# A change to a kernel

A Trainium2 kernel in raw Bass. Each change is traced through the code before it is run; then its result is given, and at the end why.

## The inputs

From the reference program:

~~~python
D_MODEL = 1024
BATCH = 1
SEQ = 128
DEPTH = 1
DEC_BATCH = 1
DEC_SEQ = 512
PAST_LEN = 128
GRID_W = 64
D_MIX = D_MODEL
D_RWKV = D_MIX // 2
D_HYENA = D_MIX - D_RWKV
RWKV_HEAD = 64
RWKV_HEADS = D_RWKV // RWKV_HEAD
DECAY_LORA = 64
ICLR_LORA = 64
GATE_LORA = 128
HYENA_ORDER = 2
FILTER_BANDS = 8
FILTER_EMB = 1 + 2 * FILTER_BANDS
FILTER_HIDDEN = 64
DECAY_TARGET = 1e-2
FAST_DECAY_PCT = 0.3
SLOW_DECAY_PCT = 1.5
N_KEYS = 128
N_EXPERTS = N_KEYS * N_KEYS
PEER_HEADS = 8
PEER_TOPK = 16
PEER_DKEY = 256
PEER_HALF = PEER_DKEY // 2
PEER_CHUNK = 128
D_IN = 3 * D_RWKV + 3 * D_HYENA
EPS = 1e-6
GN_EPS = 64e-5
kernel_name = 'hymba_rwkv7_hyena_peer_diffusion_step'
~~~

The reference program's inputs, by name, type and shape:

~~~text
x_prompt: float32 [1, 128, 1024]
x_sample: float32 [1, 512, 1024]
state_rwkv: float32 [1, 1, 2, 8, 64, 64]
c: float32 [1, 1024]
c_ctx: float32 [1024]
w_ada: float32 [1, 1024, 6144]
b_ada: float32 [1, 6144]
norm_mix: float32 [1, 1024]
norm_ffn: float32 [1, 1024]
w_in: float32 [1, 1024, 3072]
conv_w: float32 [1, 3, 3072]
w_out: float32 [1, 1024, 1024]
rwkv_w0: float32 [1, 2, 512]
rwkv_w1: float32 [1, 2, 1024, 64]
rwkv_w2: float32 [1, 2, 64, 512]
rwkv_a0: float32 [1, 2, 512]
rwkv_a1: float32 [1, 2, 1024, 64]
rwkv_a2: float32 [1, 2, 64, 512]
rwkv_g1: float32 [1, 1024, 128]
rwkv_g2: float32 [1, 128, 512]
rwkv_k_k: float32 [1, 512]
rwkv_k_a: float32 [1, 512]
rwkv_r_k: float32 [1, 2, 8, 64]
rwkv_ln_w: float32 [1, 512]
rwkv_ln_b: float32 [1, 512]
hy_f_w1: float32 [1, 17, 64]
hy_f_b1: float32 [1, 64]
hy_f_w2: float32 [1, 64, 64]
hy_f_b2: float32 [1, 64]
hy_freq: float32 [1, 2, 64]
hy_f_w3: float32 [1, 64, 2048]
hy_bias: float32 [1, 2, 512]
hy_norm: float32 [1, 512]
peer_wq: float32 [1, 1024, 2048]
peer_keys: float32 [1, 2, 8, 128, 128]
peer_u: float32 [1, 16384, 1024]
peer_v: float32 [1, 16384, 1024]
final_norm: float32 [1024]
~~~

## The kernel

This version passes the check below. Parts that the changes do not touch are left out, as marked.

~~~python
import math
from contextlib import ExitStack
import numpy as np
import concourse.bass as bass
from concourse import mybir
F32 = mybir.dt.float32
U32 = mybir.dt.uint32
ALU = mybir.AluOpType
ACT = mybir.ActivationFunctionType
AX = mybir.AxisListType
P = 128
D = 1024
KD = D // P
LC, LL = 128, 512
T = LC + LL
NT = T // P
NLT = LL // P
HD, HEADS = 64, 8
DR = HD * HEADS
PAIRS = DR // P
CH = 64
GRID = 64
NIN = 6 * DR // P
CONVROW = 80
LEVELS = 6
EXPH, TOPK, NKEY = 8, 16, 128
SLOTS = EXPH * TOPK
EPS, GN_EPS = 1e-6, 64e-5
SQD = math.exp(-0.5)
WBUF = 3
SB = 53200
RWLOADS = 15
UNITS = [(0, 0), (0, 1)] + [u for i in range(NLT) for u in ((1 + i, 0), (NLT - i, 1))]
class Own:
    def __init__(self, eng, chain):
        self.eng, self.chain, self.count, self.last, self.offset, self.passed = eng, chain, {}, None, 0, None
    def do(self, ins, sem=None):
        sem = sem or self.chain
        ins.then_inc(sem, 1)
        self.count[id(sem)] = self.count.get(id(sem), 0) + 1
        self.last = (sem, self.count[id(sem)])
    def settle(self):
        if isinstance(self.offset, int):
            self.eng.wait_ge(self.last[0], self.last[1] + self.offset)
        else:
            self.eng.wait_ge(self.last[0], self.last[1] + self.offset)
            self.eng.sem_inc(self.passed, 1)
RING = 8
GT, ND = 3, 256
ETILES = 128
UB, VB, SBUFS, GRP = 3, 2, 4, 8
QI = 32
GROUPS = ND // GRP
NPART = NKEY // QI
ROWS = (GT - 1) * 2 * SLOTS
CR = 4
def rows_by(i):
    return max(0, min(ROWS, (i - 5) * ROWS // (ETILES - 8)))
def groups_by(i):
    return min(NPART * GROUPS, GROUPS + GROUPS * (i // QI) + min(GROUPS, (i % QI + 1) * 8 // 7))
ROUTE_STEPS = {1: (0, 5), 2: (40, 52)}
FIN_ORDER = (0, 1, 3, 4, 2)
OUT_ORDER = [(t, j) for j in range(2) for t in range(1, NT)]
UNIT_ROWS = {l: 1 for l in range(12)} | {12: 1, 13: 1, 14: 1, 15: 1}
ROUND = 1.5 * 2.0 ** 23
TWO_PI = (6.28125, 2 * math.pi - 6.28125)
PI_IN = 3.1415925
PREP_PE = (1, 3, 7, 8, 9, 10, 11)
PREP_ACT = {0: 1, 1: 1, 4: 1, 5: 2, 6: 1, 8: 1, 9: 2, 10: 1}
PREP_DVE = {0: 2, 3: 2, 4: 3, 5: 2, 6: 1}
def weight_chunks():
    order = [("ada", j) for j in range(4)]
    for j in range(6):
        order += [("in", j)] + [("ada", 4 + 2 * j + i) for i in range(2) if j < 4]
    return order + [("out", j) for j in range(2)] + [("wq", j) for j in range(4)]
def program(nc, a, outs):
    y_prompt, y_sample, new_state = outs
    WCH = weight_chunks()
    slot_of = {w: n % WBUF for n, w in enumerate(WCH)}
    turn_of = {w: n // WBUF for n, w in enumerate(WCH)}
    with ExitStack() as ctx:
        def sem(name):
            return ctx.enter_context(nc.semaphore(name))
        arena = ctx.enter_context(nc.sbuf_tensor("arena", [P, SB], F32))
        ps = ctx.enter_context(nc.psum_tensor("ps", [P, 8, 512], F32))
        def at(off, *shape):
            n = int(np.prod(shape))
            v = arena[:, off:off + n]
            if len(shape) == 2:
                v = v.rearrange("p (a b) -> p a b", b=shape[1])
            elif len(shape) == 3:
                v = v.rearrange("p (a b c) -> p a b c", b=shape[1], c=shape[2])
            elif len(shape) == 4:
                v = v.rearrange("p (a b c d) -> p a b c d", b=shape[1], c=shape[2], d=shape[3])
            return v
        class Region:
            def __init__(self, start, end):
                self.at_, self.end = start, end
            def __call__(self, *shape):
                v = at(self.at_, *shape)
                self.at_ += int(np.prod(shape))
                assert self.at_ <= self.end, (self.at_, self.end)
                return v
# ... lines 104 to 108 left out
        colsB = keep(P)
        csil = keep(2, KD)
        mod = keep(48, 2)
        amp = keep(KD, 2)
        stat = keep(64)
        hv = keep(NT, 3, DR)
        epsc = keep(4)
        w_end = keep.at_
        rw = Region(w_end, SB)
        rkv = rw(NT, 3, DR)
        KK = rw(NT, DR)
        Y = rw(NT, DR)
        yT = at(rw.at_ - 2 * NT * DR, 2, 4, T)
        bon = rw(NT, HEADS)
        tanhT, aloT, gateT = rw(T), rw(T), rw(T)
        vec = {n: rw(DR) for n in ("k_k", "k_a", "ln_w", "ln_b")}
        vec.update({n: rw(2, DR) for n in ("w0", "a0", "r_k")})
        lora1 = at(rw.at_ - 5 * 2 * DR, KD, 3 * P)
        ada_row = at(rw.at_, 2, 512)
        sil = at(rw.at_ + 2 * 512, KD, 32)
        fold = at(rw.at_ + 2 * 512 + KD * 32, 2)
        sc = Region(rw.at_, SB)
        hT_at = hT.offset
        zz = sc(PAIRS, 4, 2, CH)
        two = Region(hv.offset + 3 * DR, hv.offset + NT * 3 * DR)
        tt2 = [sc(PAIRS, 4, P), two(PAIRS, 4, P)]
        wsg, av, pi_, pinv, pex = (sc(DR) for _ in range(5))
        kd2, bt2 = ([sc(DR), two(DR)] for _ in range(2))
        qT = sc(PAIRS, P)
        sc_end = sc.at_
        gblk = sc(2, PAIRS, P)
        hc = sc(2, PAIRS, P)
        st2 = [sc(2, PAIRS, P), two(2, PAIRS, P)]
        lm = two(HEADS, 4, CH)
        sn = sc(2, PAIRS, P)
        pc2 = [sc(PAIRS, 2), sc(PAIRS, 2)]
        hn = sc(4 * HEADS)
        tri = sc(2, 2, P)
        tot = sc(2)
        lmask = sc(2, 3, CH)
        i64 = sc(HD)
        hid = sc(T)
        iota_c = sc(TOPK)
        w2, a2 = (at(hT_at + i * DR, DR) for i in range(2))
        hx = Region(x.offset, x.offset + NT * D)
        fw3_c = hx(4 * DR)
        win_c = hx(DR)
        fctx, ictx = hx(2, P), hx(2, P)
        fw1, fw2 = hx(HD), hx(HD)
        hbias_c = hx(2 * DR)[0:1, :]
        zT = hx(T)
        hs = Region(rw.at_, sc_end)
        harg = hs(3, T)
        gf_c = hs(2, 2, DR)
        yf_c = hs(2, DR)
        htmp_c = hs(2, DR)
        hnorm_c = hs(DR)
        wc = [at(x.offset, KD, 512), at(hT_at + D, KD, 512)]
        xc = at(x.offset + 4 * D, D)
        g2_c = rkv[:, 0, 0, :]
        cs_ = Region(rw.at_, sc_end)
        keyT_c = cs_(2 * EXPH, NKEY)
        keyN_c = cs_(2 * EXPH, NKEY)
# ... lines 172 to 179 left out
        ids_c = ids_c.bitcast(U32)
        sv_c = at(KK.offset, 2 * EXPH, TOPK)
        si_c = at(KK.offset + 2 * EXPH * TOPK, 2 * EXPH, TOPK).bitcast(U32)
        rt = Region(hT_at + D, hT_at + KD * T)
        ts_c, tp_c, ti_c, tj_c = (rt(EXPH, TOPK) for _ in range(4))
# ... lines 185 to 229 left out
        iota16 = tk(TOPK)
# ... lines 231 to 258 left out
        def S(name):
            if name not in s:
                s[name] = sem(name)
            return s[name]
# ... lines 263 to 271 left out
        spill = nc.dram_tensor("x_spill", (P, NT, D), F32, kind="Internal").ap()
        hv_away = nc.dram_tensor("hv_away", (P, NLT, 3, DR), F32, kind="Internal").ap()
        wl = [sem(f"w_loaded{i}") for i in range(WBUF)]
        def w_free(eng, w):
            kind, j = w
            eng.wait_ge(*{"ada": (S("ada_mm"), j + 1), "in": (S("in_mm"), 4 * j + 4),
                          "out": (S("out_mm"), NLT * (j + 1)), "wq": (S("q_mm"), 2 * EXPH + 4 * j + 4)}[kind])
        def w_wait(eng, w):
            eng.wait_ge(wl[slot_of[w]], 16 * (turn_of[w] + 1))
        block = ctx.enter_context(nc.Block())
        @block.sync
        def _(sp):
            sp.dma_start(x[:, 0, :], a["x_prompt"][0]).then_inc(S("ld_x"), 16)
            sp.dma_start(cols, a["rows"][0:128, :]).then_inc(S("ld_small"), 16)
            sp.dma_start(colsB, a["rows"][128:256, :]).then_inc(S("ld_small"), 16)
            sp.dma_start(ident, a["ident"]).then_inc(S("ld_small"), 16)
            sp.dma_start(fold, a["fold"]).then_inc(S("ld_small"), 16)
            sp.dma_start(x[:, 1:NT, :], a["x_sample"][0].rearrange("(t p) d -> p t d", p=P)).then_inc(S("ld_x"), 16)
            src = {"ada": a["w_ada"], "in": a["w_in"], "out": a["w_out"], "wq": a["peer_wq"]}
            for n, (kind, j) in enumerate(WCH):
# ... lines 292 to 295 left out
                        sp.dma_start(lora1[:, :, 64 * d:64 * d + 64], a["rwkv_w1"][0, d].rearrange("(k p) n -> p k n", p=P)).then_inc(S("ld_lora"), 16)
                        sp.dma_start(lora1[:, :, 192 - 64 * d:256 - 64 * d], a["rwkv_a1"][0, d].rearrange("(k p) n -> p k n", p=P)).then_inc(S("ld_lora"), 16)
                    sp.dma_start(lora1[:, :, 256:384], a["rwkv_g1"][0].rearrange("(k p) n -> p k n", p=P)).then_inc(S("ld_lora"), 16)
                if n == 6:
                    sp.wait_ge(S("xn_ok"), 1)
                    for dst, srcv in ((win_c, a["window"][:, 0, :]), (zT[0:17, :], a["zT"]), (fw1[0:17, :], a["hy_f_w1"][0]), (fw2[0:64, :], a["hy_f_w2"][0]),
                                      (fw3_c[0:64, :], a["hy_f_w3"][0]), (fctx, a["fctx"]), (ictx, a["ictx"]),
                                      (hbias_c, a["hy_bias"][0].rearrange("o n -> (o n)").unsqueeze(0))):
                        sp.dma_start(dst, srcv).then_inc(S("ld_hc"), 16)
                if n >= WBUF and n < 18:
                    w_free(sp, WCH[n - WBUF])
                w = src[kind][0, :, 512 * j:512 * j + 512].rearrange("(k p) n -> p k n", p=P)
                sp.dma_start(ring[n % WBUF], w).then_inc(wl[n % WBUF], 16)
            def load_wc(buf, w, j):
                sp.dma_start(wc[buf], w[0, :, 512 * j:512 * j + 512].rearrange("(k p) n -> p k n", p=P)).then_inc(cw[buf], 16)
            sp.wait_ge(S("u_ok"), 6 * NT)
            sp.dma_start(hv_away, hv[:, 1:NT, :, :]).then_inc(S("hv_out"), 16)
            sp.wait_ge(S("ada_T"), 12)
            sp.dma_start(hnorm_c, a["hy_norm"][0].partition_broadcast(P)).then_inc(S("ld_hn"), 16)
            sp.wait_ge(S("lora_mm"), 3)
            ld = S("ld_rw")
            sp.dma_start(iota_c, a["iota16"]).then_inc(ld, 16)
            for nm in ("k_k", "k_a", "ln_w", "ln_b"):
                sp.dma_start(vec[nm], a["rwkv_" + nm][0].partition_broadcast(P)).then_inc(ld, 16)
            for nm in ("w0", "a0"):
                sp.dma_start(vec[nm], a["rwkv_" + nm][0].partition_broadcast(P)).then_inc(ld, 16)
            sp.dma_start(vec["r_k"], a["rwkv_r_k"][0].rearrange("d h j -> d (h j)").partition_broadcast(P)).then_inc(ld, 16)
            sp.dma_start(w2, a["rwkv_w2"][0].rearrange("d k n -> (d k) n")).then_inc(ld, 16)
            for d in range(2):
                sp.dma_start(a2[64 - 64 * d:128 - 64 * d, :], a["rwkv_a2"][0, d]).then_inc(ld, 16)
            sp.dma_start(tri, a["tri"]).then_inc(ld, 16)
            sp.dma_start(tot, a["tot"]).then_inc(ld, 16)
            sp.dma_start(lmask, a["lmask"]).then_inc(ld, 16)
            sp.dma_start(i64, a["i64"]).then_inc(ld, 16)
            sp.wait_ge(S("sn_zero"), 1)
            for d in range(2):
                for h in range(HEADS):
                    i, p = h % 2, h // 2
                    sp.dma_start(sn[64 * i:64 * i + 64, d, p, 64 * i:64 * i + 64], a["state_rwkv"][0, 0, d, h]).then_inc(S("sn_in"), 16)
            load_wc(1, a["w_out"], 1)
            sp.wait_ge(S("yb_ok"), 1)
            load_wc(0, a["w_out"], 0)
            sp.dma_start(xc, a["x_prompt"][0]).then_inc(S("ld_xc"), 16)
            sp.wait_ge(S("sn_ok"), 1)
            for d in range(2):
                for h in range(HEADS):
                    i, p = h % 2, h // 2
                    sp.dma_start(new_state[0, 0, d, h], sn[64 * i:64 * i + 64, d, p, 64 * i:64 * i + 64]).then_inc(S("out_state"), 16)
            sp.wait_ge(S("unit_ok"), 2)
# ... lines 345 to 361 left out
            def load_w(n):
                kind, j = WCH[n]
                sp.dma_start(ring[n % WBUF], src[kind][0, :, 512 * j:512 * j + 512].rearrange("(k p) n -> p k n", p=P)).then_inc(wl[n % WBUF], 16)
# ... lines 365 to 370 left out
            sp.dma_start(itab, a["itab"]).then_inc(S("ld_tab"), 16)
            sp.dma_start(hnorm, a["hy_norm"][0].partition_broadcast(P)).then_inc(S("ld_hn"), 16)
            sp.wait_ge(S("hu_mm"), 2 + 2 * NLT)
            load_w(19)
# ... lines 375 to 379 left out
            sp.dma_start(keyN, a["peer_keys"][0].rearrange("e h k d -> k (e h) d")).then_inc(S("ld_key"), 16)
            sp.dma_start(iota16, a["iota16"]).then_inc(S("ld_io"), 16)
            w_free(sp, WCH[18])
            load_w(21)
# ... lines 384 to 389 left out
            def load_u(i):
                sp.dma_start(us[i % UB], a["uT"][i].rearrange("p (k e) -> p k e", e=P)).then_inc(u_here[i % UB], 16)
            def load_v(i):
                sp.dma_start(vs[i % VB], a["peer_v"][0, P * i:P * i + P, :]).then_inc(v_here[i % VB], 16)
# ... lines 394 to 412 left out
            sp.dma_start(xr, spill).then_inc(S("ld_xr"), 16)
            sp.dma_start(fnorm, a["final_norm"].partition_broadcast(P)).then_inc(S("ld_xr"), 16)
            for n, t in enumerate(FIN_ORDER):
                sp.wait_ge(S("y_ok"), n + 1)
                dst = y_prompt[0] if t == 0 else y_sample[0, P * (t - 1):P * t, :]
                sp.dma_start(dst, yo[:, t, :]).then_inc(S("out_state"), 16)
            sp.wait_ge(S("out_state"), 16 * (16 + NT))
        @block.tensor
        def _(pe):
            pe.wait_ge(S("ld_small"), 64)
            pe.transpose(ps[:, 0, 0:P], cols, ident)
            pe.transpose(ps[:, 0, P:2 * P], colsB, ident).then_inc(S("rows_T"), 1)
            def ada(j):
                w_wait(pe, ("ada", j))
                if j >= 2:
                    pe.wait_ge(S("mod_ok"), j - 1)
                for k in range(KD):
                    r = slice(32 * (k % 4), 32 * (k % 4) + 32)
                    m = pe.matmul(ps[r, 6 + j % 2, :], sil[:, k, :], ring[slot_of["ada", j]][:, k, :], start=(k < 4), stop=(k >= 4),
                                  tile_position=(0, 32 * (k % 4)))
                m.then_inc(S("ada_mm"), 1)
            def ada_cols(j):
                pe.wait_ge(S("ada_row"), j + 1)
                for f in range(4):
                    m = pe.matmul(ps[:, 6 + j % 2, 2 * f:2 * f + 2], ada_row[:, j % 2, P * f:P * f + P], fold, start=True, stop=True)
                m.then_inc(S("ada_T"), 1)
# ... lines 439 to 444 left out
            def norm_T(first):
                pe.wait_ge(S("xn_ok"), first + 1)
                for k in range(KD):
                    n = first * KD + k
                    if n >= 3:
                        pe.wait_ge(S("hT_ok"), n - 2)
                    for t in range(NLT):
                        pe.transpose(ps[:, k % 3, P * t:P * t + P], xn[:, 1 + t, P * k:P * k + P], ident)
                    pe.transpose(ps[:, 3 + k % 3, 0:P], xn[:, 0, P * k:P * k + P], ident).then_inc(S("xT_mm"), 1)
            norm_T(0)
            pe.wait_ge(S("hT_ok"), KD)
            def to_rows(c):
                pe.wait_ge(S("conv_ok"), 4 * c + 4)
                for t in range(NT):
                    i = NT * c + t
                    if i >= 2:
                        pe.wait_ge(S("u_ok"), i - 1)
                    for f in range(4):
                        m = pe.transpose(ps[:, 4 + i % 2, P * f:P * f + P], yT[:, c % 2, f, P * t:P * t + P], ident)
                    m.then_inc(S("uT_mm"), 1)
            for n in range(NIN):
# ... lines 466 to 473 left out
                for k in range(KD):
                    m = pe.matmul(ps[:, 2 + n % 2, 0:LC], w[:, k, P * f:P * f + P], hT[:, k, 0:LC], start=(k == 0), stop=(k == KD - 1))
                m.then_inc(S("in_mm"), 1)
                if f == 3 and c < 4:
                    ada(4 + 2 * c)
# ... lines 479 to 485 left out
            def lora(i, bl, bc):
                for k in range(KD):
                    pe.matmul(ps[:, bl, :], lora1[:, k, P * i:P * i + P], hT[:, k, LC:T], start=(k == 0), stop=(k == KD - 1))
                for k in range(KD):
                    m = pe.matmul(ps[:, bc, 0:LC], lora1[:, k, P * i:P * i + P], hT[:, k, 0:LC], start=(k == 0), stop=(k == KD - 1))
                m.then_inc(S("lora_mm"), 1)
            def filter_c(o):
                for e in range(2):
                    q = slice(DR * (2 * o + e), DR * (2 * o + e) + DR)
                    m = pe.matmul(ps[:, 6 + e, :], hid[0:HD, LL:T], fw3_c[0:HD, q], start=True, stop=True)
                m.then_inc(S("hf_mm"), 1)
            def spectrum_c(v):
                for e in range(2):
                    m = pe.matmul(ps[:, 6 + e, :], fctx[:, e, :], v[e], start=True, stop=True)
                return m
            pe.wait_ge(S("ld_hc"), 8 * 16)
            pe.wait_ge(S("mod_ok"), 12)
            pe.matmul(ps[0:HD, 6, :], fw1[0:17, :], zT[0:17, 0:LL], start=True, stop=True)
            pe.matmul(ps[0:HD, 7, 0:LC], fw1[0:17, :], zT[0:17, LL:T], start=True, stop=True).then_inc(S("hid_mm"), 1)
            pe.wait_ge(S("ld_lora"), 80)
            pe.wait_ge(S("conv_ok"), NIN)
            lora(0, 0, 2)
            pe.wait_ge(S("sin_ok"), 1)
# ... lines 509 to 522 left out
            for o in range(2):
# ... lines 524 to 529 left out
                m.then_inc(S("hi_mm"), 1)
            pe.wait_ge(S("ld_rw"), 16 * RWLOADS)
            pe.wait_ge(S("lora_ok"), 3)
            pe.wait_ge(S("hz_ok"), 2)
            pe.wait_ge(S("ld_rw"), 16 * RWLOADS)
            pe.wait_ge(S("lora_ok"), 3)
            pe.wait_ge(S("sn_in"), 16 * 16)
            for e in range(2):
# ... lines 538 to 541 left out
            def prepare(n):
# ... lines 543 to 550 left out
                pe.matmul(ps[:, 0, :], tri[:, d, 0, :], wsg, start=True, stop=True)
                pe.matmul(ps[:, 7, :], tri[:, d, 1, :], wsg, start=True, stop=True).then_inc(S("r_cum"), 1)
                yield
                pe.wait_ge(S("r_exp"), 4 * n + 3)
# ... lines 555 to 583 left out
            def spread(src_col, c, bank):
                for k in range(KD):
                    m = pe.matmul(ps[:, bank + k // 4, P * (k % 4):P * (k % 4) + P],
                                  mod[:, src_col + k, c:c + 1].to_broadcast([P, P]), ident, start=True, stop=True)
                return m
# ... lines 589 to 619 left out
                def scores_c(n):
                    pe.wait_ge(S("q_ok"), n + 1)
                    if n >= 2:
                        pe.wait_ge(S("sc_ok"), n - 1)
                    pe.matmul(ps[:, 4 + n % 2, 0:NKEY], qbuf_c[:, n % 2, :], keyT_c[:, n, :], start=True, stop=True).then_inc(S("sc_mm"), 1)
# ... lines 625 to 641 left out
            def begin(n):
                first = prepare(n)
                for _ in range(7):
                    next(first)
                products(n, 0)
                products(n, 1)
# ... lines 648 to 745 left out
            def mix_T(which, ok):
                for k in range(4):
                    if k == 0:
                        pe.wait_ge(ok, NT)
                    if k >= 2:
                        pe.wait_ge(S("mix_ok"), 4 * which + k - 1)
                    elif which:
                        pe.wait_ge(S("mix_ok"), 4)
                    for t in range(1, NT):
                        v = hv[:, t, 0, P * k:P * k + P] if which else Y[:, t, P * k:P * k + P]
                        m = pe.transpose(ps[:, 2 + k % 2, P * (t - 1):P * t], v, ident)
                    m.then_inc(S("yb_T" if which else "ya_T"), 1)
# ... lines 758 to 848 left out
            def scores(n):
                pe.wait_ge(S("q_ok"), 2 * EXPH + n + 1)
                if n >= 1:
                    pe.wait_ge(S("sc_ok"), 2 * EXPH + n)
                for t in range(NLT):
                    m = pe.matmul(ps[:, 6, P * t:P * t + P], qbuf[:, n % 2, P * t:P * t + P], keyT[:, n, :], start=True, stop=True)
                m.then_inc(S("sc_mm"), 1)
# ... lines 856 to 867 left out
            def hidden(i):
                pe.wait_ge(u_here[i % UB], 16 * (i // UB + 1))
                if i >= 2:
                    pe.wait_ge(S("gel_ok"), i - 1)
                for k in range(KD):
                    m = pe.matmul(ps[:, 4 + i % 2, 0:ND], us[i % UB][:, k, :], hTd[:, k, :], start=(k == 0), stop=(k == KD - 1))
                m.then_inc(S("s_mm"), 1)
            def back(i):
                pe.wait_ge(v_here[i % VB], 16 * (i // VB + 1))
                pe.wait_ge(S("a_ok"), i + 1)
                for r in range(2):
                    for c in range(2):
                        m = pe.matmul(ps[:, 2 * r + c, :], sgel[:, i % SBUFS, P * r:P * r + P], vs[i % VB][:, 512 * c:512 * c + 512],
                                      start=(i == 0), stop=(i == ETILES - 1))
                m.then_inc(S("v_mm"), 1)
            def gate_group(g):
                pe.wait_ge(S("one_ok"), g + 1)
                if g >= 2:
                    pe.wait_ge(S("g_ev"), g - 1)
                for c in range(GRP):
                    for k in range(3):
                        m = pe.matmul(ps[:, 6 + g % 2, QI * c:QI * c + QI], one_j[:, g % 2, :, c], one_i[g % 2][:, k, :, c],
                                      start=(k == 0), stop=(k == 2))
                m.then_inc(S("one_mm"), 1)
# ... lines 892 to 915 left out
        def _(act):
            own = Own(act, S("act_ch"))
            A = act.activation
            act.wait_ge(S("cols_ok"), 1)
            own.do(A(csil[:, :, :].rearrange("p a b -> p (a b)"), cols[:, 48:64], ACT.Sigmoid), S("sig_c"))
            def norm_sq(first):
                for t in range(NT):
                    own.do(A(xn[:, t, :], x[:, t, :], ACT.Square, accum_out=stat[:, t:t + 1]), S("sq_ok"))
                act.wait_ge(S("sq_mean"), first + 1)
                own.do(A(stat[:, 16:16 + NT], stat[:, 8:8 + NT], ACT.Sqrt), S("root_ok"))
            act.wait_ge(S("ld_x"), 32)
            norm_sq(0)
            def norm_mod(first, shift):
                act.wait_ge(S("amp_ok"), first + 1)
                for k in range(KD):
                    act.wait_ge(S("xT_mm"), first * KD + k + 1)
                    A(hT[:, k, LC:T], ps[:, k % 3, :], ACT.Identity, bias=mod[:, shift + k, 1:2], scale=amp[:, k, 1:2])
                    own.do(A(hT[:, k, 0:LC], ps[:, 3 + k % 3, 0:P], ACT.Identity, bias=mod[:, shift + k, 0:1],
                             scale=amp[:, k, 0:1]), S("hT_ok"))
            def ada_out(j):
                act.wait_ge(S("ada_mm"), j + 1)
                if j >= 2:
                    act.wait_ge(S("ada_T"), j - 1)
                own.do(A(ada_row[:, j % 2, :], ps[:, 6 + j % 2, :], ACT.Copy), S("ada_row"))
# ... lines 940 to 942 left out
            def rows_out(c):
                for t in range(NT):
                    i = NT * c + t
                    act.wait_ge(S("uT_mm"), i + 1)
                    dst = rkv[:, t, c, :] if c < 3 else hv[:, t, c - 3, :]
                    own.do(A(dst, ps[:, 4 + i % 2, :], ACT.Copy), S("u_ok"))
            for n in range(NIN):
                c, f = divmod(n, 4)
                act.wait_ge(S("in_mm"), n + 1)
                if c >= 2 and f == 0:
                    act.wait_ge(S("uT_mm"), NT * (c - 1))
                w1 = colsB[:, NIN + n:NIN + n + 1]
                A(yT[:, c % 2, f, LC:T], ps[:, n % 2, :], ACT.Copy, scale=w1)
                own.do(A(yT[:, c % 2, f, 0:LC], ps[:, 2 + n % 2, 0:LC], ACT.Copy, scale=w1), S("conv_mid"))
# ... lines 957 to 961 left out
            rows_out(5)
            def lora_out(i, bl, bc, dst, fn):
                act.wait_ge(S("lora_mm"), i + 1)
                A(dst[:, LC:T], ps[:, bl, :], fn)
                own.do(A(dst[:, 0:LC], ps[:, bc, 0:LC], fn), S("lora_ok"))
            def sine(i):
                act.wait_ge(S("arg_ok"), i + 1)
                own.do(A(hid[0:HD, :], harg[0:HD, 2, :], ACT.Sin), S("sin_ok"))
            sine(0)
            lora_out(0, 0, 2, tanhT, ACT.Tanh)
            sine(1)
            lora_out(1, 1, 3, aloT, ACT.Copy)
            lora_out(2, 4, 5, gateT, ACT.Sigmoid)
            for o in range(2):
                act.wait_ge(S("hg_mm"), o + 1)
                own.do(A(gf_c[:, o, :, :], ps[:, 6:8, :], ACT.Copy), S("hg_ok"))
            act.wait_ge(S("sq_mean"), 2)
            own.do(A(bon[:, :, :].rearrange("p a b -> p (a b)"), bon[:, :, :].rearrange("p a b -> p (a b)"), ACT.Sqrt), S("root_ok"))
            act.wait_ge(S("hz_ok"), 2)
            own.do(A(yf_c[:, 0, :], hv[:, 0, 0, :], ACT.Square, accum_out=stat[:, 32:33]), S("zsq_ok"))
            act.wait_ge(S("sq_mean"), 3)
            own.do(A(stat[:, 48:49], stat[:, 40:41], ACT.Sqrt), S("root_ok"))
            def prepare(n):
                if n >= len(UNITS):
                    while True:
                        yield
                for i, v in enumerate((wsg, av)):
                    act.wait_ge(S("r_pre"), 2 * n + 1 + i)
                    own.do(A(v, v, ACT.Sigmoid), S("r_sig"))
                    yield
                act.wait_ge(S("r_cum"), 2 * n + 1)
                if n:
                    act.wait_ge(S("r_x0"), 2 * n)
                for dst, b, sign in ((pi_, 0, 1.0), (pinv, 0, -1.0), (pex, 7, 1.0)):
                    own.do(A(dst, ps[:, b, :], ACT.Exp, scale=sign), S("r_exp"))
                    yield
                act.wait_ge(S("r_cum"), 2 * n + 2)
# ... lines 999 to 1006 left out
            def start_x(n):
                act.wait_ge(S("r_ops"), n + 1)
                if n >= 1:
                    act.wait_ge(S("r_yl"), n)
                own.do(A(zz[:, :, 0, :, :].rearrange("p u i j -> p u (i j)"), pex.rearrange("p (u x) -> p u x", x=P), ACT.Copy), S("r_x0"))
            def begin(n):
                first = prepare(n)
                for _ in range(10):
                    next(first)
                start_x(n)
            def norm2_sq(part, tiles):
                for v, t in tiles:
                    own.do(A(v[1], v[0], ACT.Square, accum_out=stat[:, t:t + 1]), S("n2_sq"))
                act.wait_ge(S("sq_mean"), 5 + 3 * part)
                lo, hi = tiles[0][1], tiles[-1][1] + 1
                own.do(A(stat[:, 16 + lo:16 + hi], stat[:, 8 + lo:8 + hi], ACT.Sqrt), S("root_ok"))
            def context_tile():
# ... lines 1024 to 1026 left out
                own.do(A(mixT[:, 4:8, :].rearrange("p a b -> p (a b)"), ps[:, 3, :], ACT.Copy), S("mixc_ok"))
                act.wait_ge(S("sq_mean"), 4)
                own.do(A(KK[:, 0, 0:HEADS], KK[:, 0, 0:HEADS], ACT.Sqrt), S("root_ok"))
                act.wait_ge(S("mixc_T"), 2)
# ... lines 1031 to 1041 left out
                def scores_c(n):
                    act.wait_ge(S("sc_mm"), n + 1)
                    own.do(A(scx[:, n, :], ps[:, 4 + n % 2, 0:NKEY], ACT.Copy), S("sc_ok"))
# ... lines 1045 to 1055 left out
            for n, (t, d) in enumerate(UNITS):
# ... lines 1057 to 1080 left out
                if n == 3:
                    act.wait_ge(S("top_sub"), 1)
                    tsf_c = ts_c[:, :, :].rearrange("p a b -> p (a b)")
                    A(tsf_c, tsf_c, ACT.Exp).then_inc(S("top_exp"), 1)
            act.wait_ge(S("sq_mean"), 6)
            own.do(A(KK[:, 0, 0:NLT * HEADS], KK[:, 0, 0:NLT * HEADS], ACT.Sqrt), S("root_ok"))
            def mix_out(which):
                for k in range(4):
                    act.wait_ge(S("yb_T" if which else "ya_T"), k + 1)
                    own.do(A(hTl[:, 4 * which + k, :], ps[:, 2 + k % 2, :], ACT.Copy), S("mix_ok"))
# ... lines 1091 to 1102 left out
            for t in range(NLT):
                own.do(A(yf[:, 0, t, :], hv[:, 1 + t, 0, :], ACT.Square, accum_out=stat[:, 33 + t:34 + t]), S("zsq_ok"))
            act.wait_ge(S("sq_mean"), 7)
            own.do(A(stat[:, 49:48 + NT], stat[:, 41:40 + NT], ACT.Sqrt), S("root_ok"))
            mix_out(1)
# ... lines 1108 to 1123 left out
            def sc_out(n):
                act.wait_ge(S("sc_mm"), 2 * EXPH + n + 1)
                act.wait_ge(S("s1_ok"), n)
                own.do(A(scl[:, n % 4, :, :].rearrange("p t k -> p (t k)"), ps[:, 6, :], ACT.Copy), S("sc_ok"))
# ... lines 1128 to 1135 left out
            def gelu_out(i):
                act.wait_ge(S("s_mm"), i + 1)
                if i >= SBUFS:
                    act.wait_ge(S("v_mm"), i - SBUFS + 1)
                A(sgel[:, i % SBUFS, :], ps[:, 4 + i % 2, 0:ND], ACT.Gelu).then_inc(S("gel_ok"), 1)
            def gates_out(g):
                act.wait_ge(S("one_mm"), g + 1)
                q, k = divmod(g, GROUPS)
                if q >= 2:
                    act.wait_ge(S("a_ok"), QI * (q - 1))
                A(gmat[:, QI * (q % 2):QI * (q % 2) + QI, GRP * k:GRP * k + GRP], ps[:, 6 + g % 2, 0:QI * GRP].rearrange("p (t i) -> p i t", i=QI),
                  ACT.Copy).then_inc(S("g_ev"), 1)
            def route_exp(n):
                act.wait_ge(S("top_sub"), n)
                A(tsf, tsf, ACT.Exp).then_inc(S("top_exp"), 1)
# ... lines 1151 to 1175 left out
            for n, t in enumerate(FIN_ORDER):
                act.wait_ge(S("x2_ok"), 2 * NLT + n + 1)
                A(sqj[:, t, :], xr[:, t, :], ACT.Square, accum_out=stat[:, t:t + 1]).then_inc(S("n2_sq"), 1)
                act.wait_ge(S("sq_mean"), 8 + n + 1)
                A(stat[:, 16 + t:17 + t], stat[:, 8 + t:9 + t], ACT.Sqrt).then_inc(S("root_ok"), 1)
        @block.vector
        def _(dve):
            own = Own(dve, S("dve_ch"))
            V = dve
# ... lines 1185 to 1194 left out
            def norm_rows(first):
                dve.wait_ge(S("sq_ok"), NT * (first + 1))
                own.do(V.tensor_scalar(stat[:, 8:8 + NT], stat[:, 0:NT], 1.0 / D, EPS, ALU.mult, ALU.add), S("sq_mean"))
                dve.wait_ge(S("root_ok"), first + 1)
                own.do(V.reciprocal(stat[:, 24:24 + NT], stat[:, 16:16 + NT]))
                own.settle()
                for t in range(NT):
                    i = V.tensor_scalar(xn[:, t, :], x[:, t, :], stat[:, 24 + t:25 + t], None, ALU.mult)
                own.do(i, S("xn_ok"))
            norm_rows(0)
            def mod_out(j):
                dve.wait_ge(S("ada_T"), j + 1)
                o = mod[:, 4 * j:4 * j + 4, :]
                own.do(V.tensor_tensor(o, ps[:, 6 + j % 2, 0:8].rearrange("p (a b) -> p a b", b=2),
                                       cols[:, 4 * j:4 * j + 4].unsqueeze(2).to_broadcast([P, 4, 2]), ALU.add), S("mod_ok"))
            def amplitude(scale, gain):
                own.settle()
                own.do(V.scalar_tensor_tensor(amp, mod[:, scale:scale + KD, :], 1.0,
                                              cols[:, gain:gain + KD].unsqueeze(2).to_broadcast([P, KD, 2]),
                                              ALU.add, ALU.mult), S("amp_ok"))
# ... lines 1215 to 1249 left out
            def filter_of(o, banks, w, tmp, even, odd, bias):
                V.tensor_tensor(tmp[:, 0, :], ps[:, banks, :], w, ALU.mult)
                chain(V.tensor_tensor(tmp[:, 1, :], ps[:, banks + 1, :], w, ALU.mult))
                own.do(V.tensor_tensor(even, tmp[:, 0, :], tmp[:, 1, :], ALU.add))
                if bias is not None:
                    own.settle()
                    own.do(V.tensor_tensor(even[0:1, :], even[0:1, :], bias[0:1, DR * o:DR * o + DR], ALU.add))
                return V.tensor_tensor(odd, tmp[:, 0, :], tmp[:, 1, :], ALU.subtract)
            def filtered(banks, tmp, gc, gs, yc, ys):
                V.tensor_tensor(yc, ps[:, banks, :], gc, ALU.mult)
                V.tensor_tensor(tmp[:, 0, :], ps[:, banks + 1, :], gs, ALU.mult)
                V.tensor_tensor(ys, ps[:, banks + 1, :], gc, ALU.mult)
                chain(V.tensor_tensor(tmp[:, 1, :], ps[:, banks, :], gs, ALU.mult))
                V.tensor_tensor(yc, yc, tmp[:, 0, :], ALU.subtract)
                return V.tensor_tensor(ys, ys, tmp[:, 1, :], ALU.add)
            dve.wait_ge(S("ld_hc"), 8 * 16)
            for o in range(2):
                dve.wait_ge(S("hf_mm"), o + 1)
                if o:
                    dve.wait_ge(S("hg_mm"), 1)
                own.do(filter_of(o, 6, win_c, htmp_c, yf_c[:, 0, :], yf_c[:, 1, :], hbias_c), S("hf_ok"))
                own.settle()
            bonf = bon[:, :, :].rearrange("p a b -> p (a b)")
            dve.wait_ge(S("u_ok"), 6 * NT)
            dve.wait_ge(S("lora_ok"), 3)
            dve.wait_ge(S("ld_rw"), 16 * RWLOADS)
            for t in range(NT):
                own.do(V.tensor_tensor(KK[:, t, :], rkv[:, t, 1, :], vec["k_k"], ALU.mult))
            own.settle()
            sq = Y[:, :, :].rearrange("p t (h j) -> p t h j", j=HD)
            own.do(V.tensor_tensor(Y, KK, KK, ALU.mult))
            own.settle()
            own.do(V.tensor_reduce(bon, sq, AX.X, ALU.add))
            own.settle()
            own.do(V.tensor_scalar(bonf, bonf, 1e-24, None, ALU.max), S("sq_mean"))
            dve.wait_ge(S("root_ok"), 2)
            own.do(V.reciprocal(bonf, bonf))
            own.settle()
            for t in range(NT):
                k = KK[:, t, :].rearrange("p (h j) -> p h j", j=HD)
                own.do(V.tensor_tensor(k, k, bon[:, t, :].unsqueeze(2).to_broadcast([P, HEADS, HD]), ALU.mult))
            own.settle()
            V.memset(bonf, 0.0)
            V.memset(Y, 0.0)
            V.memset(gblk, 0.0)
            V.memset(st2[0], 0.0)
            own.do(V.memset(hc, 0.0))
            own.settle()
            dve.wait_ge(S("hg_mm"), 2)
            dve.wait_ge(S("hg_ok"), 2)
            for o in range(2):
# ... lines 1301 to 1305 left out
            dve.wait_ge(S("zsq_ok"), 1)
            own.do(V.tensor_scalar(stat[:, 40:41], stat[:, 32:33], 1.0 / DR, EPS, ALU.mult, ALU.add), S("sq_mean"))
            dve.wait_ge(S("root_ok"), 3)
            chain(V.reciprocal(stat[:, 56:57], stat[:, 48:49]))
            dve.wait_ge(S("ld_hn"), 16)
# ... lines 1311 to 1314 left out
            def prepare(n):
# ... lines 1316 to 1318 left out
                t, d = UNITS[n]
                R, K, kd, bt = rkv[:, t, 0, :], rkv[:, t, 1, :], kd2[n % 2], bt2[n % 2]
                dve.wait_ge(S("r_lora"), n + 1)
                own.do(V.tensor_tensor(wsg, ps[:, 0, :], vec["w0"][:, d, :], ALU.add), S("r_pre"))
                yield
                own.do(V.tensor_tensor(av, ps[:, 7, :], vec["a0"][:, d, :], ALU.add), S("r_pre"))
                yield
                dve.wait_ge(S("r_sig"), 2 * n + 2)
                own.do(V.scalar_tensor_tensor(kd, av, -1.0, vec["k_a"], ALU.add, ALU.mult))
# ... lines 1328 to 1335 left out
                own.settle()
                own.do(V.tensor_tensor(bt, bt, vec["r_k"][:, d, :], ALU.mult))
                yield
                own.settle()
                own.do(V.tensor_reduce(hn[:, 0:HEADS], bt.rearrange("p (h j) -> p h j", j=HD), AX.X, ALU.add))
                own.settle()
                own.do(V.tensor_tensor(bon[:, t, :], bon[:, t, :], hn[:, 0:HEADS], ALU.add))
                yield
                dve.wait_ge(S("r_exp"), 4 * n + 3)
                V.scalar_tensor_tensor(bt, av, -1.0, pinv, ALU.mult, ALU.mult)
                yield
                V.tensor_tensor(pex, pex, KK[:, t, :], ALU.mult)
                V.tensor_tensor(pi_, pi_, R, ALU.mult)
                yield
# ... lines 1350 to 1352 left out
            def mask(n, p):
                d = UNITS[n][1]
                b = 4 * (p % 2)
                dve.wait_ge(S("r_s1"), 4 * n + p + 1)
                V.tensor_tensor(lm[:, 2 * p:2 * p + 2, :, :].rearrange("p h (m e) t -> p h m (e t)", e=2),
                                ps[:, b:b + 2, 0:2 * P].rearrange("p h (m x) -> p h m x", m=2),
                                lmask[:, d, 0:2, :].rearrange("p a b -> p (a b)").unsqueeze(1).unsqueeze(1).to_broadcast([P, 2, 2, P]), ALU.mult)
                own.do(V.tensor_tensor(zz[:, p, 2, :, :], ps[:, b:b + 2, 2 * P:2 * P + CH],
                                       lmask[:, d, 2:3, :].to_broadcast([P, 2, CH]), ALU.mult), S("r_mask"))
            def begin(n):
                first = prepare(n)
                for _ in range(10):
                    next(first)
                mask(n, 0)
                mask(n, 1)
            def group_norm(lo, hi):
                Yh = Y[:, lo:hi, :].rearrange("p t (h j) -> p (t h) j", j=HD)
                Kh = KK[:, lo:hi, :].rearrange("p t (h j) -> p (t h) j", j=HD)
                nt = hi - lo
                TH = nt * HEADS
                mu, var = vec["k_k"][:, 0:TH], KK[:, 0, 0:TH]
                bc = lambda v: v.unsqueeze(2).to_broadcast([P, TH, HD])
                chain(V.tensor_reduce(mu, Yh, AX.X, ALU.add))
                chain(V.tensor_scalar(mu, mu, 1.0 / HD, None, ALU.mult))
                chain(V.tensor_tensor(Yh, Yh, bc(mu), ALU.subtract))
                chain(V.tensor_tensor(Kh, Yh, Yh, ALU.mult))
                chain(V.tensor_reduce(mu, Kh, AX.X, ALU.add))
                own.do(V.tensor_scalar(var, mu, 1.0 / HD, GN_EPS, ALU.mult, ALU.add), S("sq_mean"))
                dve.wait_ge(S("root_ok"), (4 if lo == 0 else 6))
                chain(V.reciprocal(mu, var))
                chain(V.tensor_tensor(Yh, Yh, bc(mu), ALU.mult))
                over = lambda v: v.unsqueeze(1).to_broadcast([P, nt, DR])
                Yt, Kt = Y[:, lo:hi, :], KK[:, lo:hi, :]
                chain(V.tensor_tensor(Yt, Yt, over(vec["ln_w"]), ALU.mult))
                chain(V.tensor_tensor(Yt, Yt, over(vec["ln_b"]), ALU.add))
                for t in range(lo, hi):
                    own.do(V.tensor_tensor(KK[:, t, :].rearrange("p (h j) -> p h j", j=HD), rkv[:, t, 2, :].rearrange("p (h j) -> p h j", j=HD),
                                           bon[:, t, :].unsqueeze(2).to_broadcast([P, HEADS, HD]), ALU.mult))
                own.settle()
                chain(V.tensor_tensor(Yt, Yt, Kt, ALU.add))
# ... lines 1393 to 1395 left out
            def norm2_rows(part, tiles):
                lo, hi = tiles[0][2], tiles[-1][2] + 1
                a8, a16, a24 = (stat[:, c + lo:c + hi] for c in (8, 16, 24))
                dve.wait_ge(S("n2_sq"), hi)
                own.do(V.tensor_scalar(a8, stat[:, lo:hi], 1.0 / D, EPS, ALU.mult, ALU.add), S("sq_mean"))
                dve.wait_ge(S("root_ok"), 5 + 3 * part)
                chain(V.reciprocal(a24, a16))
                for v, o, t in tiles:
                    m = V.tensor_scalar(o, v, stat[:, 24 + t:25 + t], None, ALU.mult)
                own.do(m, S("n2_xn"))
# ... lines 1406 to 1510 left out
            def route_sub(ts, tsum, done):
                V.tensor_tensor(ts, ts, tsum[:, 0:EXPH].unsqueeze(2).to_broadcast([P, EXPH, TOPK]), ALU.subtract).then_inc(S(done), 1)
            def route_gate(ts, tsum, to, done=None):
                chain(V.tensor_reduce(tsum[:, 0:EXPH], ts, AX.X, ALU.add))
                chain(V.reciprocal(tsum[:, EXPH:2 * EXPH], tsum[:, 0:EXPH]))
                own.do(V.tensor_tensor(to.rearrange("p (h k) -> p h k", k=TOPK), ts,
                                       tsum[:, EXPH:2 * EXPH].unsqueeze(2).to_broadcast([P, EXPH, TOPK]), ALU.mult), done)
                own.settle()
# ... lines 1519 to 1543 left out
            def aside(n, l):
                if n in (2, 3):
                    for _ in range(2 if l % 2 else 3):
                        next(croute, None)
                if n >= 4:
                    for _ in range(UNIT_ROWS.get(l, 0)):
                        next(crow, None)
# ... lines 1551 to 1610 left out
            def rows_c(k):
                for _ in range(k):
                    next(crow, None)
# ... lines 1614 to 1648 left out
            own.do(V.tensor_scalar(stat[:, 41:40 + NT], stat[:, 33:32 + NT], 1.0 / DR, EPS, ALU.mult, ALU.add), S("sq_mean"))
            dve.wait_ge(S("root_ok"), 7)
            chain(V.reciprocal(stat[:, 57:56 + NT], stat[:, 49:48 + NT]))
            dve.wait_ge(S("ld_hn"), 32)
# ... lines 1653 to 1676 left out
            def row(n):
                dve.wait_ge(row_here[n % RING], (n // RING + 1) * 16)
                if n >= 2:
                    dve.wait_ge(S("g_used"), n - 1)
# ... lines 1681 to 1700 left out
            def split_gates(d):
                dve.wait_ge(S("slT_ok"), d + 1)
                w = gates[:, d, :]
                rown.do(V.tensor_copy(slot5[:, 2, d, :], w))
                rown.settle()
                rown.do(V.tensor_tensor(rest[:, d, :], w, slot5[:, 2, d, :], ALU.subtract))
                rown.settle()
                rown.do(V.tensor_copy(slot5[:, 3, d, :], rest[:, d, :]))
                rown.settle()
                rown.do(V.tensor_tensor(slot5[:, 4, d, :], rest[:, d, :], slot5[:, 3, d, :], ALU.subtract))
                rown.settle()
# ... lines 1712 to 1726 left out
            def weigh(i):
                dve.wait_ge(S("gel_ok"), i + 1)
                dve.wait_ge(S("g_ev"), GROUPS * (i // QI + 1))
                V.tensor_tensor(sgel[:, i % SBUFS, :], sgel[:, i % SBUFS, :], gmat[:, i % (2 * QI), :], ALU.mult).then_inc(S("a_ok"), 1)
            def finish(k):
# ... lines 1732 to 1742 left out
                dve.wait_ge(S("n2_sq"), NT + k + 1)
                V.tensor_scalar(stat[:, 8 + t:9 + t], stat[:, t:t + 1], 1.0 / D, EPS, ALU.mult, ALU.add).then_inc(S("sq_mean"), 1)
                dve.wait_ge(S("root_ok"), 8 + k + 1)
                rown.do(V.reciprocal(stat[:, 24 + t:25 + t], stat[:, 16 + t:17 + t]))
                rown.settle()
                V.scalar_tensor_tensor(yo[:, t, :], xr[:, t, :], stat[:, 24 + t:25 + t], fnorm, ALU.mult, ALU.mult).then_inc(S("y_ok"), 1)
            def route_tile(t):
                return route(sv[:, t - 1, :, :], si[:, t - 1, :, :], sif, cand, ts, tp, ti, tj, tsum, iota16,
                             edd[:, t - GT, 0, :] if t >= GT else eid[:, 0, :], edd[:, t - GT, 1, :] if t >= GT else eid[:, 1, :], eid[:, 2, :],
                             None if t >= GT else (ids[:, t - 1, :], "eid_ok"))
            def gate_tile(t, n):
                dve.wait_ge(S("top_exp"), n)
                if t >= GT:
                    route_gate(ts, tsum, edd[:, t - GT, 2, :], S("sl_ok"))
                else:
                    route_gate(ts, tsum, wall[:, t - 1, :])
# ... lines 1759 to 1822 left out
def small_rows(i):
    r = np.zeros((256, P), np.float32)
    r[0:48] = np.asarray(i["b_ada"])[0].reshape(48, P)
    r[48:56] = np.asarray(i["c_ctx"]).reshape(KD, P)
    r[56:64] = np.asarray(i["c"])[0].reshape(KD, P)
    r[64:72] = np.asarray(i["norm_mix"])[0].reshape(KD, P)
    r[72:80] = np.asarray(i["norm_ffn"])[0].reshape(KD, P)
    r[80, 0:64] = np.asarray(i["hy_f_b1"])[0]
    r[81, 0:64] = np.asarray(i["hy_f_b2"])[0]
    r[82:84, 0:64] = np.asarray(i["hy_freq"])[0]
    r[128:128 + 3 * NIN] = np.asarray(i["conv_w"])[0].reshape(3 * NIN, P)
    return r
OUTS = [(1, LC, D), (1, LL, D), (1, 1, 2, HEADS, HD, HD)]
RAW = ["x_prompt", "x_sample", "state_rwkv", "w_ada", "w_in", "w_out", "rwkv_w0", "rwkv_w1", "rwkv_w2", "rwkv_a0",
       "rwkv_a1", "rwkv_a2", "rwkv_g1", "rwkv_g2", "rwkv_k_k", "rwkv_k_a", "rwkv_r_k", "rwkv_ln_w", "rwkv_ln_b",
       "hy_f_w1", "hy_f_w2", "hy_f_w3", "hy_bias", "hy_norm", "peer_wq", "peer_keys", "peer_u", "peer_v", "final_norm"]
def layout(inputs):
# ... lines 1840 to 1845 left out
    before = [same & (i < j), same & (i > j)]
# ... lines 1847 to 1857 left out
        for nm, m in (("f", f), ("i", inv)):
# ... lines 1859 to 1873 left out
    arrays["iota128"] = np.tile(np.arange(P, dtype=np.float32), (P, 1))
    arrays["iota16"] = np.tile(np.arange(TOPK, dtype=np.float32), (P, 1))
    arrays["i64"] = np.tile(np.eye(HD, dtype=np.float32), (2, 1))
    return arrays
def kernel(**inputs):
    import concourse.bacc as bacc
    from concourse.bass_utils import run_bass_kernel_spmd
    nc = bacc.Bacc("TRN2", target_bir_lowering=False, num_devices=1)
    arrays = layout(inputs)
    aps = {n: nc.dram_tensor(f"in_{n}", v.shape, mybir.dt.from_np(v.dtype), kind="ExternalInput").ap() for n, v in arrays.items()}
    outs = [nc.dram_tensor(f"out_{i}", shape, F32, kind="ExternalOutput").ap() for i, shape in enumerate(OUTS)]
    program(nc, aps, outs)
    r = run_bass_kernel_spmd(nc, [{f"in_{n}": v for n, v in arrays.items()}], core_ids=[0])
    return tuple(r.results[0][f"out_{i}"] for i in range(len(OUTS)))
~~~

## The check

Each version is built for the chip and then run in the instruction-level simulator with its race detector on. The run must end, and the outputs must be finite and agree with the reference within bounds. A version can fail by a data race, a semaphore race, a deadlock, NaN or inf, wrong values, a read of memory that it has not written, or a refusal by the build. The simulator fills memory that was never written with NaN and refuses most reads of bytes that still belong to an earlier tile.

## Change 1, to the kernel above

~~~diff
--- before.py
+++ after.py
@@ -121,7 +121,7 @@
         yT = at(rw.at_ - 2 * NT * DR, 2, 4, T)
         bon = rw(NT, HEADS)
         tanhT, aloT, gateT = rw(T), rw(T), rw(T)
-        vec = {n: rw(DR) for n in ("k_k", "k_a", "ln_w", "ln_b")}
+        vec = {n: rw(DR) for n in ("gn_mu", "k_a", "ln_w", "ln_b")}
         vec.update({n: rw(2, DR) for n in ("w0", "a0", "r_k")})
         lora1 = at(rw.at_ - 5 * 2 * DR, KD, 3 * P)
         ada_row = at(rw.at_, 2, 512)
@@ -149,6 +149,7 @@
         i64 = sc(HD)
         hid = sc(T)
         iota_c = sc(TOPK)
+        kk_row = sc(DR)
         w2, a2 = (at(hT_at + i * DR, DR) for i in range(2))
         hx = Region(x.offset, x.offset + NT * D)
         fw3_c = hx(4 * DR)
@@ -308,14 +309,17 @@
                 sp.dma_start(ring[n % WBUF], w).then_inc(wl[n % WBUF], 16)
             def load_wc(buf, w, j):
                 sp.dma_start(wc[buf], w[0, :, 512 * j:512 * j + 512].rearrange("(k p) n -> p k n", p=P)).then_inc(cw[buf], 16)
+            sp.wait_ge(S("in_mm"), NIN)
+            sp.dma_start(kk_row, a["rwkv_k_k"][0].partition_broadcast(P)).then_inc(S("ld_small"), 16)
+            ld = S("ld_rw")
+            for dst, name in ((iota_c, "iota16"), (tri, "tri"), (tot, "tot"), (lmask, "lmask"), (i64, "i64")):
+                sp.dma_start(dst, a[name]).then_inc(ld, 16)
             sp.wait_ge(S("u_ok"), 6 * NT)
             sp.dma_start(hv_away, hv[:, 1:NT, :, :]).then_inc(S("hv_out"), 16)
             sp.wait_ge(S("ada_T"), 12)
             sp.dma_start(hnorm_c, a["hy_norm"][0].partition_broadcast(P)).then_inc(S("ld_hn"), 16)
             sp.wait_ge(S("lora_mm"), 3)
-            ld = S("ld_rw")
-            sp.dma_start(iota_c, a["iota16"]).then_inc(ld, 16)
-            for nm in ("k_k", "k_a", "ln_w", "ln_b"):
+            for nm in ("k_a", "ln_w", "ln_b"):
                 sp.dma_start(vec[nm], a["rwkv_" + nm][0].partition_broadcast(P)).then_inc(ld, 16)
             for nm in ("w0", "a0"):
                 sp.dma_start(vec[nm], a["rwkv_" + nm][0].partition_broadcast(P)).then_inc(ld, 16)
@@ -323,10 +327,6 @@
             sp.dma_start(w2, a["rwkv_w2"][0].rearrange("d k n -> (d k) n")).then_inc(ld, 16)
             for d in range(2):
                 sp.dma_start(a2[64 - 64 * d:128 - 64 * d, :], a["rwkv_a2"][0, d]).then_inc(ld, 16)
-            sp.dma_start(tri, a["tri"]).then_inc(ld, 16)
-            sp.dma_start(tot, a["tot"]).then_inc(ld, 16)
-            sp.dma_start(lmask, a["lmask"]).then_inc(ld, 16)
-            sp.dma_start(i64, a["i64"]).then_inc(ld, 16)
             sp.wait_ge(S("sn_zero"), 1)
             for d in range(2):
                 for h in range(HEADS):
@@ -975,8 +975,9 @@
             for o in range(2):
                 act.wait_ge(S("hg_mm"), o + 1)
                 own.do(A(gf_c[:, o, :, :], ps[:, 6:8, :], ACT.Copy), S("hg_ok"))
-            act.wait_ge(S("sq_mean"), 2)
-            own.do(A(bon[:, :, :].rearrange("p a b -> p (a b)"), bon[:, :, :].rearrange("p a b -> p (a b)"), ACT.Sqrt), S("root_ok"))
+                if o == 0:
+                    act.wait_ge(S("sq_mean"), 2)
+                    own.do(A(bon[:, :, :].rearrange("p a b -> p (a b)"), bon[:, :, :].rearrange("p a b -> p (a b)"), ACT.Sqrt), S("root_ok"))
             act.wait_ge(S("hz_ok"), 2)
             own.do(A(yf_c[:, 0, :], hv[:, 0, 0, :], ACT.Square, accum_out=stat[:, 32:33]), S("zsq_ok"))
             act.wait_ge(S("sq_mean"), 3)
@@ -1262,19 +1263,19 @@
                 chain(V.tensor_tensor(tmp[:, 1, :], ps[:, banks, :], gs, ALU.mult))
                 V.tensor_tensor(yc, yc, tmp[:, 0, :], ALU.subtract)
                 return V.tensor_tensor(ys, ys, tmp[:, 1, :], ALU.add)
-            dve.wait_ge(S("ld_hc"), 8 * 16)
-            for o in range(2):
+            bonf = bon[:, :, :].rearrange("p a b -> p (a b)")
+            def context_filter(o):
                 dve.wait_ge(S("hf_mm"), o + 1)
                 if o:
                     dve.wait_ge(S("hg_mm"), 1)
                 own.do(filter_of(o, 6, win_c, htmp_c, yf_c[:, 0, :], yf_c[:, 1, :], hbias_c), S("hf_ok"))
                 own.settle()
-            bonf = bon[:, :, :].rearrange("p a b -> p (a b)")
+            dve.wait_ge(S("ld_hc"), 8 * 16)
+            context_filter(0)
             dve.wait_ge(S("u_ok"), 6 * NT)
-            dve.wait_ge(S("lora_ok"), 3)
-            dve.wait_ge(S("ld_rw"), 16 * RWLOADS)
+            dve.wait_ge(S("ld_small"), 80)
             for t in range(NT):
-                own.do(V.tensor_tensor(KK[:, t, :], rkv[:, t, 1, :], vec["k_k"], ALU.mult))
+                own.do(V.tensor_tensor(KK[:, t, :], rkv[:, t, 1, :], kk_row, ALU.mult))
             own.settle()
             sq = Y[:, :, :].rearrange("p t (h j) -> p t h j", j=HD)
             own.do(V.tensor_tensor(Y, KK, KK, ALU.mult))
@@ -1282,6 +1283,7 @@
             own.do(V.tensor_reduce(bon, sq, AX.X, ALU.add))
             own.settle()
             own.do(V.tensor_scalar(bonf, bonf, 1e-24, None, ALU.max), S("sq_mean"))
+            context_filter(1)
             dve.wait_ge(S("root_ok"), 2)
             own.do(V.reciprocal(bonf, bonf))
             own.settle()
@@ -1370,7 +1372,7 @@
                 Kh = KK[:, lo:hi, :].rearrange("p t (h j) -> p (t h) j", j=HD)
                 nt = hi - lo
                 TH = nt * HEADS
-                mu, var = vec["k_k"][:, 0:TH], KK[:, 0, 0:TH]
+                mu, var = vec["gn_mu"][:, 0:TH], KK[:, 0, 0:TH]
                 bc = lambda v: v.unsqueeze(2).to_broadcast([P, TH, HD])
                 chain(V.tensor_reduce(mu, Yh, AX.X, ALU.add))
                 chain(V.tensor_scalar(mu, mu, 1.0 / HD, None, ALU.mult))
~~~

### Trace

1. The hunks in order.
- Layout: the `vec` key `"k_k"` becomes `"gn_mu"`, with the same DR words. `kk_row = sc(DR)` is added after `iota_c`.
- Sync queue: a new wait `in_mm >= NIN`, then the `kk_row` load on `ld_small`. Five loads follow on `ld_rw` (`iota_c`, `tri`, `tot`, `lmask`, `i64`), ahead of the `u_ok` wait.
- Sync queue: the old `iota_c` load goes and the `vec` loop drops `k_k`. The four late loads `tri`, `tot`, `lmask`, `i64` go.
- Scalar queue: the Sqrt of `bon` moves between the two `gf_c` copies.
- Vector queue: `context_filter(0)` runs, then the KK work, then `context_filter(1)`. The waits on `lora_ok` 3 and `ld_rw` go, and a wait on `ld_small` 80 comes in.
- `group_norm` takes `mu` from `vec["gn_mu"]`.

2. Layout. Does `kk_row` overlap something live? `harg`, `gf_c`, `yf_c`, `htmp_c` and `hnorm_c` lie in `hs`, which ends at `sc_end`. `kk_row` is carved after `hid` and `iota_c`, past `sc_end`. `ada_row`, `sil` and `fold` occupy 1024 + 256 + 2 = 1282 words from `rw.at_`, while `zz` alone is 4·4·2·64 = 2048, so they stay inside `zz`. No printed buffer live at that time shares `kk_row`. The growth is 512 words, 2 KiB per partition. The full total depends on left-out `keep` lines and cannot be formed.

3. Early loads of `tri`, `tot`, `lmask`, `i64` and `iota_c`. Are their bytes still used by an earlier phase? `tri` follows `gblk`, `hc`, `st2[0]`, `sn`, `pc2` and `hn`, all carved after `sc_end`. The `hs` scratch cannot reach it, and neither can `lora1`, which starts at `rw.at_ - 5120` and is 8·384 = 3072 words long. The destinations are free when `in_mm` reaches 24. Nothing conflicts.

4. `ld_small`. The start has four loads (`cols`, `colsB`, `ident`, `fold`), value 64. The fifth gives 80. The TensorE wait `pe.wait_ge(S("ld_small"), 64)` stands first on its queue, and the fifth load is issued only after `in_mm` 24, which that queue produces later. The fifth increment can therefore never fill the first wait. The Vector wait for 80 needs every load complete, so `kk_row` has landed before the KK multiply.

5. KK written earlier. `yT` is 2·4·640 = 5120 words and lies over KK (2560) and Y (2560). Its last readers are the transposes of `to_rows(5)`. The Vector queue waits `u_ok` 30, and each `u_ok` follows a ScalarE copy that waited `uT_mm`. The last `rows_out(5)` copy waited `uT_mm` 30, so the transposes have finished. `lora_ok` protected `lora1` and the gate tiles, which the KK work does not touch. This removal is covered.

6. The moved Sqrt. Could the reordering form a cycle? ScalarE waits `hg_mm` 1, copies `gf_c[:,0]`, then waits `sq_mean` 2. VectorE raises `sq_mean` to 2 before `context_filter(1)`, and needs only `hf_mm` 1, `u_ok` 30 and `ld_small` 80 to get there. VectorE then waits `hf_mm` 2 and `hg_mm` 1. Some TensorE lines of the filter phase (509 to 522) are left out, but the Sqrt never waits for the second filter. Root value 2 follows, then `hg_mm` 2 and its copy. No cycle shows here.

7. `bon` and the scratch. `reciprocal(bonf)` waits `root_ok` 2, which orders it after the Sqrt. `context_filter(1)` writes `htmp_c` and `yf_c`, neither of which overlaps `bon`, KK or Y. The `yf_c` overwrite is still guarded by `hg_mm` 1. The scratch is as well separated as before.

8. `gn_mu`. Its first write in `group_norm` is `tensor_reduce(mu, Yh, ...)`, before `tensor_scalar(mu, mu, ...)`. It needs no load. Some lines of `group_norm` are left out, but the printed uses all go through `mu`.

9. Count of `ld_rw`. The old sequence was `iota_c` 1; `k_k`, `k_a`, `ln_w`, `ln_b` up to 5; `w0`, `a0` up to 7; `r_k` 8; `w2` 9; `a2` twice, 11; `tri` 12; `tot` 13; `lmask` 14; `i64` 15. That equals `RWLOADS = 15`, so the left-out lines need add none. The new sequence is five early loads, 5; `k_a`, `ln_w`, `ln_b` up to 8; `w0`, `a0` up to 10; `r_k` 11; `w2` 12; `a2` twice, 14. The fifteenth, `k_k`, now signals `ld_small`. Each load adds 16, so `ld_rw` ends at 224.

10. Does any hunk alter `RWLOADS`? None does; it stays 15, so its waits ask for 240. The Vector wait was removed, but the TensorE queue still holds `pe.wait_ge(S("ld_rw"), 16 * RWLOADS)` twice, after the context Hyena inverse and before `pe.wait_ge(S("sn_in"), 16 * 16)`. With at most 224 the first can never pass. TensorE stops there. ScalarE then waits for `r_pre` in `prepare`, and the sync queue for `yb_ok`.

11. Could another fault come before that stop? The early transfers, the filter split and the KK work closed in steps 2 to 7. The Trainium skill's DMA page says a completion raises its semaphore by 16 in all, so no spare increment can make up the missing 16.

12. Forecast. The certain fault, on every schedule, is the unreachable wait for 240 against a final 224. The unformed space total is only a possibility, with 2 KiB of growth. The run should stop with TensorE waiting for ever on `ld_rw`.

Verdict before the run: it deadlocks (chance of passing: 2 in 100).

### Result

The version deadlocked.

~~~text
DeadlockException: Deadlock detected!
simulate(): machine quiescent with 29 timeline(s) still parked — deadlock:
  core 0 I-12987: parked on SemWait { wait: SyncWait { sync_type: semaphore, id: 247, ant_name: Some("r_pre"), wait_mode: sem_ge_imm, wait_value: Some(1), wait_reg: None }, receive_overhead_ns: 8 }
  core 0 I-14800: parked on SemWait { wait: SyncWait { sync_type: semaphore, id: 193, ant_name: Some("st_mm"), wait_mode: sem_ge_imm, wait_value: Some(1), wait_reg: None }, receive_overhead_ns: 7 }
[cut]
~~~

## Trying a fix

Steps 9 and 10 found it: fourteen loads leave `ld_rw` at 224 while TensorE waits for 240. `r_pre` at 1 fits ScalarE's first `prepare`; the `st_mm` line is likely downstream, and the message is cut. The constant must follow the count, curing both printed waits.

~~~diff
--- before.py
+++ after.py
@@ -30,5 +30,5 @@
 WBUF = 3
 SB = 53200
-RWLOADS = 15
+RWLOADS = 14
 UNITS = [(0, 0), (0, 1)] + [u for i in range(NLT) for u in ((1 + i, 0), (NLT - i, 1))]
 class Own:
~~~

Both TensorE waits now ask for 224, the sum of all fourteen loads, so they still prove that every table has landed. VectorE's later reads of those tables stay ordered through `r_lora` and `r_s1`. The build already accepted the layout, and ScalarE likely passed the moved Sqrt. What remains is a second fault behind the stop: a race or an overlap of `kk_row` in left-out lines. That risk looks small. Chance of passing: 88 in 100.

The patched version passed the check.

The pass confirms that 224 is reachable and that no second fault lay behind the stop in the simulator; the patched version was not run on a chip. The patch cures the fault, since both TensorE waits still ask for every load on `ld_rw`, and it gives up no part of the change. The printed part of the message does not show the TensorE wait on `ld_rw`; the pass with only `RWLOADS` altered ties the stop to it. The remark on `st_mm` was a guess. That ScalarE had passed the moved Sqrt follows from the printed wait on `r_pre` at 1, which ScalarE reaches in its first `prepare`, after the Sqrt on the same queue. No run tested the early loads or the filter split alone.

## Why change 1 failed

The rule comes from the code: a wait must not exceed the sum of its semaphore's increments. Before the change the fifteen loads on `ld_rw` matched `RWLOADS = 15`, so the TensorE waits were met exactly when every load had landed. The change moved one load and left the constant behind.

A chip would hang too: the Trainium skill's DMA page has each DMA raise its semaphore by exactly the stated 16, and its hang page names an unsatisfiable wait as a cause. Not run on a chip.

The trace in hindsight. The forecast before the first run was right, and by the real cause. Steps 9 and 10 decided it.

Step 6 is false where it says VectorE "needs only `hf_mm` 1, `u_ok` 30 and `ld_small` 80": `dve.wait_ge(S("ld_hc"), 8 * 16)` stands before `context_filter(0)` too, at 128. It adds no cycle.

Step 6 also rested on the left-out filter lines, and step 10's "the sync queue for `yb_ok`" on a producer that is not printed, and it is false: VectorE raises `yb_ok` before its wait for `st_mm`, so the sync queue goes on to its wait for `sn_ok`. Step 2's total could not be formed. The pass of the patched version, which alters only `RWLOADS`, settles that the space fits, and that the moved Sqrt and the early loads together raise no fault in the simulator.

To carry over. When a change moves a load from one semaphore to another, recount both semaphores' increments and compare each total with every wait on it, including a wait written through a constant such as `RWLOADS` on an engine the diff does not touch.
